# Trunk layer with retention, recurrent branch, merge gates and gated feed-forward

A Trainium2 kernel in Tile, and a series of changes to it. Each change is traced through the code, then its result is given.

`record` describes the whole layer as operations on virtual tiles: projections, retention heads, a recurrent branch, gated merges, and a feed-forward block with a final norm. Each projection but that of the values is a `Job` whose weights and activations are cut into blocks and block sums, split into a rounded F32R part and its remainder, and multiplied on PE into PSUM banks. Vector and scalar operations finish the halves of `d` in `emit` and `done`, while DMAs from SP move weights and DRAM scratch such as `ss_d`, `xb_d` and `x1_d`. `Prog.add` compares each access with the earlier ones on the same base and, where the two conflict, enters the earlier operation in `pred`, except between two PE operations neither of which is marked `side`. `run` repeats the list scheduler `forward`, which gives tiles slots of one SBUF arena of 105 units, and `emit` issues the operations in order of their start times, with semaphores supplied by the framework.

## The inputs

The reference program's inputs, by name, type and shape:

~~~text
x: float32 [1, 1024, 1024]
positions: int32 [1, 1024]
norm1_w: float32 [1, 1024]
w_in: float32 [1, 1024, 7168]
merge_gate_b: float32 [1, 2, 1024]
ret_gn_w: float32 [1, 1024]
w_ret_o: float32 [1, 1024, 1024]
lru_conv_w: float32 [1, 4, 1024]
lru_conv_b: float32 [1, 1024]
lru_w_r: float32 [1, 4, 256, 256]
lru_b_r: float32 [1, 4, 256]
lru_w_i: float32 [1, 4, 256, 256]
lru_b_i: float32 [1, 4, 256]
lru_lambda: float32 [1, 1024]
w_lru_o: float32 [1, 1024, 1024]
w_out: float32 [1, 1024, 1024]
norm2_w: float32 [1, 1024]
ffn_w_up: float32 [1, 1024, 6144]
ffn_conv_w: float32 [1, 3, 3072]
ffn_conv_b: float32 [1, 3072]
ffn_w_down: float32 [1, 3072, 1024]
norm_f_w: float32 [1024]
~~~

## The kernel

This version passes the check below. Parts that the changes do not touch are left out, as marked.

~~~python
import heapq
import math
import sys
from collections import deque
from contextlib import contextmanager
import numpy as np
import concourse.bass as bass
import concourse.tile as tile
from concourse import mybir
from concourse._compat import with_exitstack
F32 = mybir.dt.float32
F32R = mybir.dt.float32r
I32 = mybir.dt.int32
AF = mybir.ActivationFunctionType
ALU = mybir.AluOpType
P = 128
D = 1024
T = 1024
KT = 8
TH = 512
FF = 3072
HEADS = 4
EPS = 1e-6
_PARAMS = [
# ... lines 25 to 28 left out
PCOL = {}
# ... lines 30 to 33 left out
NPAR = _n
C_INVF, C_KDEC, C_GEPS, C_MASK, C_ID = 0, 1, 5, 9, 9 + 512
NCONST = 9 + 512 + 128
def _consts():
    c = np.zeros((P, NCONST), np.float64)
    c[:, C_INVF] = np.tile((10000.0 ** (-(np.arange(64) / 64.0))).astype(np.float32), 2)
# ... lines 40 to 54 left out
def _bits(x, n):
    if x == 0.0:
        return 0.0
    e = math.floor(math.log2(abs(x))) + 1
    s = 2.0 ** (n - e)
    return math.trunc(x * s) / s
def _turn_pieces(scale):
    from fractions import Fraction
    pi = Fraction(314159265358979323846264338327950288419716939937510, 10 ** 50)
# ... lines 64 to 72 left out
class VT:
    __slots__ = ("kind", "shape", "dt", "acc", "real", "slot", "left", "plan", "end", "name", "whole", "tracked", "w",
                 "alt")
    def __init__(self, kind, shape, dt, name):
        self.kind, self.shape, self.dt, self.name = kind, shape, dt, name
        self.acc = []
# ... lines 79 to 84 left out
    def __init__(self, n, long):
        self.n, self.busy, self.long = n, 0, long
        self.free = np.zeros(n)
        self.last = np.zeros((-(-n // 4), 4))
        self.known = {}
    def by(self, w):
        return self.free[:self.n // w * w].reshape(-1, w).max(1)
    def fits(self, w, t):
        if w not in self.known:
            self.known[w] = self.by(w).min()
        return self.known[w] <= t
# ... lines 96 to 111 left out
    def give(self, at, w, t):
        self.free[at:at + w] = t
        self.last.reshape(-1)[at:at + w] = 0.0
        self.known = {}
        self.busy -= w
class Fixed:
    __slots__ = ("real", "shape", "acc", "tracked", "whole", "kind", "dt")
    def __init__(self, real, shape, tracked=True):
        self.real, self.shape, self.tracked = real, tuple(shape), tracked
        self.acc = []
        self.whole = False
        self.kind = self.dt = None
class Ref:
    __slots__ = ("base", "ops", "shape", "box", "dims")
    def __init__(self, base, ops=(), shape=None, box=None, dims=()):
        self.base, self.ops = base, ops
        self.shape = tuple(base.shape) if shape is None else shape
        self.box, self.dims = box, dims
# ... lines 130 to 147 left out
    def bitcast(self, dt):
        return Ref(self.base, self.ops + (("bitcast", dt),), self.shape, self.box, self.dims)
    def alias(self, dt):
        return Ref(self.base, self.ops + (("alias", dt),), self.shape, self.box, self.dims)
    @property
    def dt(self):
        casts = [o[1] for o in self.ops if o[0] in ("bitcast", "alias")]
        return casts[-1] if casts else self.base.dt
    def rearrange(self, pat, **kw):
        return Ref(self.base, self.ops + (("rearrange", pat, kw),), self.shape, self.box or ())
    def view(self, f, n=None):
        return Ref(self.base, self.ops + (("view", f),), self.shape if n is None else (self.shape[0], n), self.box or ())
    def to_broadcast(self, shape):
        return Ref(self.base, self.ops + (("bcast", shape),), tuple(shape), self.box or ())
# ... lines 162 to 178 left out
    def n(self):
        return math.prod(self.shape[1:])
    @property
    def psum(self):
        return self.base.kind in ("g", "a")
def _hit(whole, a, b):
    if whole or not a or not b:
        return True
    return all(x[0] < y[1] and y[0] < x[1] for x, y in zip(a, b))
def _covers(whole, a, b):
    if whole or not a:
        return True
    return bool(b) and all(x[0] <= y[0] and y[1] <= x[1] for x, y in zip(a, b))
# ... lines 192 to 194 left out
TABLES = {AF.Gelu_apprx_tanh: "gelu", AF.Sigmoid: "sig", AF.Tanh: "exp", AF.Exp: "exp", AF.Sqrt: "sqrt",
          AF.Silu: "silu", AF.Sin: "silu"}
class Engine:
    def __init__(self, prog, name):
        self.prog, self.name = prog, name
    def __getattr__(self, how):
        def call(*args, **kw):
            return self.prog.add(self, how, args, kw, sys._getframe(1).f_lineno)
        return call
class Prog:
    CAP = {"u": 0, "sm": 0, "g": 0, "a": 0}
# ... lines 206 to 213 left out
    def add(self, eng, how, args, kw, line):
        o = Op()
        o.i, o.eng, o.how, o.args, o.kw = len(self.ops), eng.name, how, args, kw
        o.start, o.tab, o.dma, o.line = None, None, 0, line
        o.bias = 0.0
        o.side, o.slack, o.floor, o.hold = self.side, self.slack, self.floor, self.hold
        outs, ins = [args[0]], [a for a in args[1:] if isinstance(a, Ref)]
        for k, v in kw.items():
            if isinstance(v, Ref):
                (outs if k == "accum_out" else ins).append(v)
        self.cost(o, how, outs[0].n, outs, ins, args, kw)
        pred, uses = {}, []
        both = [(r, False) for r in ins] + [(r, True) for r in outs]
        both = [(r.base, r.box or (), w) for r, w in both if r.base.tracked]
        for b, box, w in both:
            if isinstance(b, VT) and b not in uses:
                uses.append(b)
            for q, qw, qbox in b.acc:
                if (w or qw) and _hit(b.whole, box, qbox):
                    if q.eng == "PE" and o.eng == "PE":
                        if not (o.side or q.side):
                            continue
                        pred[q.i] = max(pred.get(q.i, 0), q.occ)
                    else:
                        pred[q.i] = max(pred.get(q.i, 0), q.lat)
        for b, box, w in both:
            if w:
                if b.whole and o.eng == "PE":
                    b.acc = [x for x in b.acc if x[0].eng != "PE"]
                else:
                    b.acc = [x for x in b.acc if x[0] is o or not _covers(b.whole, box, x[2])]
            b.acc.append((o, w, box))
        for q in self.after:
            pred[q.i] = max(pred.get(q.i, 0), q.lat)
        self.after = []
        o.pred, o.uses, o.succ = [(self.ops[i], l) for i, l in pred.items()], uses, []
        for q, l in o.pred:
            q.succ.append((o, l))
        if how == "matmul" and self.side is None:
            o.occ = 430.0
        o.side = bool(o.side)
        o.pos = self.t
        if o.eng == "PE":
            self.t += o.occ
        self.ops.append(o)
        return o
# ... lines 260 to 355 left out
    def run(self, caps):
        best = None
        self.prune()
        rng = np.random.default_rng(self.SEED)
        for o in self.ops:
            if o.eng != "PE" and all(v.kind == "u" for v in o.uses):
                o.bias = self.JITTER * rng.random()
        for _ in range(self.ROUNDS):
            try:
                self.forward(caps)
            except RuntimeError as e:
                print(str(e)[:60])
                break
            if best is None or self.span < best[0]:
                best = (self.span, self.order, [(v, v.slot) for o in self.order for v in o.allocs], [
                    (o, o.start, o.allocs) for o in self.order])
            self.blame()
        self.span, self.order, slots, starts = best
        for v, i in slots:
            v.slot = i
        for o, t, a in starts:
            o.start, o.allocs = t, a
        return self.order
# ... lines 379 to 395 left out
    def forward(self, caps):
# ... lines 397 to 403 left out
        STEP = 500.0
# ... lines 405 to 408 left out
        def bin_(t):
            return min(nb - 1, max(0, int((t - base) / STEP)))
# ... lines 411 to 438 left out
        CAPU = caps["u"]
# ... lines 440 to 442 left out
        def logical(t):
            return min(t - slip, main[0].pos + 500.0) if main else t - slip
# ... lines 445 to 517 left out
        while n < total:
# ... lines 519 to 521 left out
            if not events:
                left = [o for o in ops if o.start is None]
                raise RuntimeError(f"stuck: {len(left)} left; " + "; ".join(
                    f"{o.i} {o.eng} {o.how} ls {o.ls:.0f} pos {o.pos:.0f} nleft {nleft[o.i]}" for o in left[:12])
                    + f" free u {places.n - places.busy} g {len(free['g'])} a {len(free['a'])}")
            t = heapq.heappop(events)
            while events and events[0] <= t:
                heapq.heappop(events)
            for e in ("PE", "ACT", "DVE", "SP", "POOL"):
                if clock[e] > t:
                    continue
                while soon[e] and soon[e][0][0] <= t:
                    _, i = heapq.heappop(soon[e])
                    heapq.heappush(ready[e], (ops[i].ls, i))
                pick, key, seen, held = None, 1e18, 0, []
                while ready[e] and seen < self.LOOK:
                    k, i = heapq.heappop(ready[e])
                    held.append((k, i))
                    if k >= key:
                        break
                    o = ops[i]
                    if not can(o, t):
                        continue
                    seen += 1
                    if e == "ACT" and o.tab and o.tab != tab:
                        k += self.SWITCH
# ... lines 548 to 554 left out
                for k, i in held:
                    if pick is None or i != pick.i:
                        heapq.heappush(ready[e], (k, i))
                if pick is not None:
                    idle = 0
                    start(pick, t)
        order.sort(key=lambda o: (o.start, o.i))
        self.order = order
        self.span = max(o.start + o.lat for o in order)
    EAGER = 12000
    EARLY = 20000
    FETCH = 24000
    SEED, JITTER, ROUNDS, STALL, URGE = 4, 400.0, 7, 150.0, 6000.0
    BEGIN = 400
    TILE = 800.0
    LAND = 1900.0
    AHEAD, FIRST = 4, 14
    SPARE = 1
    SWITCH = 12000
    LOOK = 12
    MARGIN = 0.0
    LONG = 1e9
    PACE = 1.02
    def emit(self, engines, make, behind):
        at, sent = {}, []
        for o in self.order:
            if o.line not in at:
                at[o.line] = eval(compile("\n" * (o.line - 1) + "lambda f, a, k: f(*a, **k)", __file__, "eval"))
            for v in o.allocs:
                v.real = make(v)
            for r in (*o.args, *o.kw.values()):
                if isinstance(r, Ref) and any(k[0] == "alias" for k in r.ops) and r.base.alt is None:
                    r.base.alt = make(r.base, F32R)
            real = engines[o.eng]
            args = [a.ap() if isinstance(a, Ref) else a for a in o.args]
            kw = {k: a.ap() if isinstance(a, Ref) else a for k, a in o.kw.items()}
            inst = at[o.line](getattr(real, o.how), args, kw)
            if o.dma and o.eng == "SP" and len(sent) < self.FIRST:
                if len(sent) >= self.AHEAD:
                    behind(inst, sent[-self.AHEAD])
                sent.append(inst)
SMALL = (("par", (P, NPAR)), ("cst", (P, NCONST)), ("st", (P, 16)), ("nst", (P, 7, 8)), ("lt", (P, 2, 8)),
         ("state0", (P, 256)), ("state1", (P, 256)), ("bst", (P, 4, 6)),
         ("mv", (P, 4, 2)), ("rs", (P, 3, 4)), ("rowt", (P, T)),
         ("ones", (P, 1)), ("rcol", (P, 2, 32)), ("rrow", (P, 2, 32)))
PRE = (0, 0, 4, 2)
HALVED = ("w2", "w3", "u0", "u1")
SPILL = (("row", (2, 1, T)), ("og", (KT, P, T)), ("u", (KT, P, T)), ("y", (KT, P, T)), ("sg", (2, KT, P, T)), ("t1", (KT, P, T)),
         ("x1", (T, D)), ("xb", (KT, P, T)), ("td", (3, 4, 2, P, 2, TH)), ("to", (2, 4, 2, P, 2, TH)), ("ff", (3, 8, P, 2, 4, P)), ("rot", (4, P, T)),
         ("ss", (sum(PRE), 2, 2, P, T)), ("v", (2, KT, P, TH)),
         ("kt", (HEADS, 2, 4, P, P)), ("ot", (HEADS, 2, 4, P, 2, P)))
PASSES = ((0, 0), (0, 1), (1, 0))
CAPS = {"u": 105, "sm": 4, "g": 6, "a": 2}
STD_L = 0
STD_U = 0
STD_W = 0
STD_RO = 0
STD_LO = 0
LEAD = 3
LEADU = 4
LEADI = 4
RATE = 3.5
SLACK = 45000.0
FLOOR1 = 26000
HOLD2 = 14000.0
WARM = 8
DUM = 6
UNI = 0
UNU = 1
TSLACK = 8000.0
TURN0, TURNSLACK = 5, 20000.0
TEARLY = 6000.0
RNORM = 0
LATE2 = 2
SQSLACK = 40000.0
PRE_AT = 4
PRE_STEP = 1
DOWN_AT = (5, 7, 9, 11, 13, 15)
SEQ = "g y0 h0 x0 g y1 h1 x1 g y2 h2 x2 g y3 h3 x3 g g g g"
FLAT, PAIR, QUAD = (P, 2 * TH), (P, 2, TH), (P, 2, 2, TH)
class Job:
    def __init__(self, src, op, emit, done=None, post=None, fast=True, pre=None, js=(0, 1, 2, 3), shape=FLAT,
                 fine=False, early=False, pres=None, late=False):
        self.src, self.op, self.emit, self.done, self.post = src, op, emit, done, post
        self.fast, self.pre, self.js, self.shape, self.fine, self.early, self.pres = fast, pre, js, shape, fine, early, pres
        self.late = late
def record(prog, fx):
    V, S, G, PE, SY = (Engine(prog, n) for n in ("DVE", "ACT", "POOL", "PE", "SP"))
    par, cst, st, nst, lt = (fx[n] for n in ("par", "cst", "st", "nst", "lt"))
    rst, bst, mv, rs = fx["rst"], fx["bst"], fx["mv"], fx["rs"]
    row_d, og_d, u_d, y_d, sg_d, t1_d, x1_d, xb_d, td_d, to_d, ff_d, rot_d, ss_d, v_d, kt_d, ot_d = (
        fx[n + "_d"] for n in ("row", "og", "u", "y", "sg", "t1", "x1", "xb", "td", "to", "ff", "rot", "ss", "v", "kt", "ot"))
    x, positions, normf, w_in, w_v, w_ro, w_lo, w_out, w_up, w_dn, w_gate, out, xt = (
        fx[n] for n in ("x", "positions", "normf", "w_in", "w_v", "w_ro", "w_lo", "w_out", "w_up", "w_dn", "w_gate", "out", "xt"))
    ident = cst[:, C_ID:C_ID + P]
    def get(name, shape=(P, TH), dt=F32):
        return Ref(VT("u", shape, dt, name))
    def sm():
        return Ref(VT("sm", (P, P), F32, "sc"))
    def bank(kind="g"):
        return Ref(VT(kind, (P, TH), F32, kind))
    def pc(name, i):
        return par[:, PCOL[name] + i:PCOL[name] + i + 1]
    def cut(t, h):
        if h is None:
            return t
        return t[:, h] if len(t.shape) == 3 else t[:, TH * h:TH * h + TH]
    def ph(d):
        return d.rearrange("p (h c) -> p h c", h=2)
    @contextmanager
    def within(slack, side=False):
        was = prog.slack, prog.side
        prog.slack, prog.side = slack, side
        yield
        prog.slack, prog.side = was
    def split(src, name, here=False):
        hi = get(name + "h", src.shape, F32R)
        lo = src.alias(F32R) if here else get(name + "l", src.shape, F32R)
        S.copy(hi, src)
        V.tensor_sub(lo, src, hi.bitcast(F32))
        return hi, lo
    def blocks(jb):
        raw, blk, sums = {}, {}, []
        def load(m):
            if m not in raw:
                if jb.fine:
                    raw[m] = get("wf"), get("wf")
                    for h in range(2):
                        SY.dma_start(raw[m][h], cut(jb.src(m), h))
                else:
                    raw[m] = get("wr", FLAT)
                    SY.dma_start(raw[m], jb.src(m))
            return raw[m]
        def both(a, b, t, here=False):
            hi, lo = split(t, "w", here)
            blk[a], blk[b] = (hi, lo, 0), (hi, lo, TH)
        def block(nm):
            if nm in blk:
                return blk[nm]
            if nm in ("A11", "A12") or not jb.fast:
                m = int(nm[1]) - 1
                if jb.fine:
                    hi, lo = split(load(m)[int(nm[2]) - 1], "w", True)
                    blk[nm] = hi, lo, 0
                else:
                    both(f"A{m + 1}1", f"A{m + 1}2", load(m), not jb.fast or jb.pres is not None)
            elif jb.pres is not None:
                if nm == "A22":
                    t = get("wf")
                    SY.dma_start(t, cut(jb.src(1), 1))
                    blk[nm] = *split(t, "w", True), 0
                else:
                    i = int(nm[1])
                    p, done = jb.pres
                    if done:
                        v, t = get("wh", FLAT, F32R), get("wr", FLAT, F32R)
                        SY.dma_start(v.bitcast(F32), p[i // 2, 0])
                        SY.dma_start(t.bitcast(F32), p[i // 2, 1])
                        for c, n in ((0, nm), (TH, f"S{i + 1}")):
                            blk[n] = v, t, c
                    else:
                        t = get("wr", FLAT)
                        SY.dma_start(t, p[i // 2, 0])
                        both(nm, f"S{i + 1}", t, True)
            elif nm == "S1":
                r1, r2 = load(0), load(1)
                s = get("ws", FLAT)
                V.tensor_add(cut(s, 0), cut(r2, 0), cut(r2, 1))
                V.tensor_add(cut(s, 1), cut(s, 0), cut(r1, 0))
                sums.append(s)
                both("S1", "S2", s)
            elif nm == "S3":
                r1, r2 = load(0), load(1)
                V.tensor_add(cut(r1, 0), cut(r1, 0), cut(r2, 0))
                V.tensor_add(cut(r1, 1), cut(r1, 1), cut(sums[0], 1))
                both("S3", "S4", r1, True)
            else:
                hi, lo = split(cut(load(1), 1), "w", True)
                blk[nm] = hi, lo, 0
            return blk[nm]
        return block
    back, count, todo = deque(), [0], []
    def advance(budget):
        budget *= max(1, len(back))
        while back and budget > 0:
            prog.floor = 60000.0
            with within(SLACK, True):
                c = next(back[0], None)
            prog.floor = -1e9
            if c is None:
# ... lines 745 to 747 left out
    def drain():
        while back:
            advance(1e9)
    def after(jb):
        g = jb.post() if jb.post is not None else None
        if g is not None:
            back.append(g)
        count[0] += 1
        if todo and count[0] >= PRE_AT and (count[0] - PRE_AT) % PRE_STEP == 0:
            back.append(presum(*todo.pop(0)))
    def mm_std(group):
        made = [(blocks(jb), [get("ua", jb.shape), get("ub", jb.shape)]) for jb in group]
        for h in range(2):
            for jb, (block, d) in zip(group, made):
                ps = [bank(), bank()]
                for k in range(KT):
                    o = jb.op[f"B{k // 4 + 1}{h + 1}", k % 4]
                    for m in range(2):
# ... lines 766 to 784 left out
    def mm_fast(jb):
        block = blocks(jb)
        d = [get("ua", jb.shape), get("ub", jb.shape)]
        X, Y, Z = bank(), bank(), bank()
        def prod(ps, an, bn, first):
            hi, lo, c0 = block(an)
            n = 0
# ... lines 792 to 798 left out
            advance(RATE)
        def keep(ps, m, h, scale=1.0):
            with within(1200.0):
                S.activation(cut(d[m], h), ps, AF.Copy, scale=scale)
        def total(ps, m, h):
            u = cut(d[m], h)
            with within(1200.0):
                (V.tensor_sub if m else V.tensor_add)(u, u, ps)
        def second():
            prod(Y, "A12", "B21", False)
            with within(1500.0):
                jb.emit(0, 0, Y, d[0], 1.0)
# ... lines 811 to 857 left out
    def more_of(*gens):
        for g in gens:
            yield from g
    def run(jobs, lead=0):
        jobs = deque(jobs)
        while jobs:
            jb = jobs.popleft()
            if jb.fast:
                steps = mm_fast(jb)
                if lead and jobs:
                    more = mm_fast(jobs.popleft())
                    for _ in range(lead):
                        next(steps)
                        next(more)
                    for _ in more_of(steps, more):
                        pass
                    lead = 0
                for _ in steps:
                    pass
                continue
            group = [jb]
            while jobs and not jobs[0].fast and jobs[0].op is jb.op:
                group.append(jobs.popleft())
            mm_std(group)
    def pair_src(w, i):
        return lambda m: w[i, m]
    def rstd_of(dst, var, tmp):
        S.activation(tmp, var, AF.Sqrt)
        V.reciprocal(dst, tmp)
        V.tensor_mul(tmp, dst, dst)
        V.tensor_mul(tmp, tmp, var)
        V.tensor_scalar(tmp, tmp, -0.5, 1.5, ALU.mult, ALU.add)
        V.tensor_mul(dst, dst, tmp)
    def put(op, name, jp, made):
        for i in range(2):
            op[name, 2 * jp + i] = made[0][:, i], made[1][:, i]
    def sums_of(fetch, dst, jp):
        b = {(kh, h): fetch(f"B{kh + 1}{h + 1}", jp) for kh in range(2) for h in range(2)}
        yield 1.8
        t = get("ds", PAIR)
        V.tensor_sub(t, b[0, 0], b[0, 1])
        SY.dma_start(dst[0, jp], t)
        yield 1.8
        V.tensor_sub(b[0, 1], b[1, 1], b[0, 1])
        SY.dma_start(dst[2, jp], b[0, 1])
        yield 1.8
        V.scalar_tensor_tensor(b[1, 1], t, -1.0, b[1, 1], ALU.mult, ALU.subtract)
        SY.dma_start(dst[1, jp], b[1, 1])
        yield 1.8
        V.scalar_tensor_tensor(b[1, 0], b[1, 1], -1.0, b[1, 0], ALU.mult, ALU.subtract)
        SY.dma_start(dst[3, jp], b[1, 0])
        yield 1.8
    def presum(src, dst, halved):
        def keep(t, to):
            if halved:
                hi, lo = split(t, "w", True)
                SY.dma_start(to[0], hi.bitcast(F32))
                SY.dma_start(to[1], lo.bitcast(F32))
            else:
                SY.dma_start(to[0], t)
        r1, r2, s = get("wr", FLAT), get("wr", FLAT), get("ws", FLAT)
        SY.dma_start(r1, src(0))
        SY.dma_start(r2, src(1))
        yield 0.6
        V.tensor_add(cut(s, 0), cut(r2, 0), cut(r2, 1))
        yield 0.6
        V.tensor_add(cut(s, 1), cut(s, 0), cut(r1, 0))
        yield 0.6
        V.tensor_add(cut(r1, 0), cut(r1, 0), cut(r2, 0))
        yield 0.6
        V.tensor_add(cut(r1, 1), cut(r1, 1), cut(s, 1))
        yield 0.6
        keep(s, dst[0])
        yield 1.2
        keep(r1, dst[1])
        yield 1.2
    pre_of = {}
    for kind, w, first, n in (("r", w_ro, 0, PRE[0]), ("l", w_lo, 0, PRE[1]), ("w", w_out, 0, PRE[2]),
                              ("u", w_up, STD_U, PRE[3])):
        for i in range(first, first + n):
            d, f = ss_d[len(todo)], f"{kind}{i}" in HALVED
            pre_of[kind, i] = d, f
            todo.append((pair_src(w, i), d, f))
    def sums_from(op, src):
        for i in range(4):
            for jp in range(2):
                t = get("td", PAIR)
                SY.dma_start(t, src[i, jp])
                put(op, f"T{i + 1}", jp, split(t, "b", True))
    def operand(op, fetch, names, here=True):
        for n in names:
            for jp in range(2):
                put(op, n, jp, split(fetch(n, jp), "b", here))
    def of_quads(q):
        return lambda n, jp: q[2 * (int(n[1]) - 1) + jp][:, :, int(n[2]) - 1, :]
    def tsets(op, fetch, own=False):
        for jp in range(2):
            b11, b12, b21, b22 = (fetch(n, jp) for n in ("B11", "B12", "B21", "B22"))
            t1, t2 = get("ts", PAIR), get("ts", PAIR)
            V.tensor_sub(t1, b11, b12)
            put(op, "T1", jp, split(t1, "b"))
            V.scalar_tensor_tensor(t2, t1, -1.0, b22, ALU.mult, ALU.subtract)
            put(op, "T2", jp, split(t2, "b"))
            V.tensor_sub(b12, b22, b12)
            put(op, "T3", jp, split(b12, "b", own))
            V.scalar_tensor_tensor(t2, t2, -1.0, b21, ALU.mult, ALU.subtract)
            put(op, "T4", jp, split(t2, "b", True))
    row, rcol, rrow = {0: fx["rowt"]}, fx["rcol"], fx["rrow"]
    def rows_of(r, side, at):
        with within(None, side):
            V.tensor_copy(rcol[:, at, 0:8], r)
            V.transpose(rrow[:, at], rcol[:, at])
            for a in range(4):
                SY.dma_start(row_d[at].view(lambda d, a=a: d.rearrange("o (t a j) -> a (o t) j", a=4, j=32)[a], T // 4),
                             rrow[32 * a:32 * a + 8, at])
            SY.dma_start(row[0], row_d[at].to_broadcast((P, T)))
    def scaled_split(t, w, name):
        hi, lo = get(name + "h", t.shape, F32R), get(name + "l", t.shape, F32R)
        S.activation(hi, t, AF.Copy, scale=w)
        V.scalar_tensor_tensor(lo, t, w, hi.bitcast(F32), ALU.mult, ALU.subtract)
        return hi, lo
    def rescale(q, ch, name):
        t = q[ch // 2][:, ch % 2]
        V.scalar_tensor_tensor(t, t, pc(name, ch), row[0].rearrange("p (h c) -> p h c", h=2), ALU.mult, ALU.mult)
    def start_transposed():
        if UNI:
            q = {(kh, h, jp): get("xq", PAIR) for h in range(2) for kh in range(2) for jp in range(2)}
            for h in range(2):
                for k in range(KT):
                    t = q[k // 4, h, k % 4 // 2][:, k % 2]
                    SY.dma_start(t, xt[h, k])
# ... lines 989 to 1042 left out
    def rotary_tables():
        MAGIC = 12582912.0
# ... lines 1045 to 1050 left out
        V.tensor_scalar(ang, ang, cst[:, C_INVF:C_INVF + 1], None, ALU.mult)
        def rnd(dst, src, scale=1.0):
            V.tensor_scalar(dst, src, scale, MAGIC, ALU.mult, ALU.add)
            V.tensor_scalar(dst, dst, -MAGIC, None, ALU.add)
# ... lines 1055 to 1071 left out
        p3 = two_pi - p1 - p2
        def wrap(dst):
            rnd(m, dst, 1.0 / two_pi)
            for p in (p1, p2, p3):
                V.scalar_tensor_tensor(dst, m, -p, dst, ALU.mult, ALU.add)
# ... lines 1077 to 1106 left out
        def emit(m, h, src, d, sign):
            t = cut(d, h)
            if func is not None:
                S.activation(t, src, func, scale=sign)
            elif src.psum:
                S.activation(t, src, AF.Copy, scale=sign)
        return emit
    def into(d):
        def done(m, t):
            d[m] = t
        return done
    def store(at):
        def done(m, t):
            SY.dma_start(at(m), t)
        return done
# ... lines 1122 to 1267 left out
    def ret_out(hd, gg):
# ... lines 1269 to 1280 left out
        if hd >= 2:
            yield from sums_of(from_dram(og_d), to_d[0], hd - 2)
    def with_row(done, func=None, bias=None):
        def then(m, t):
            V.tensor_mul(t, t, row[0])
# ... lines 1286 to 1290 left out
        def emit(m, h, src, d, sign):
            t = cut(d, h)
            if scaled:
                S.copy(t, src)
                V.tensor_mul(t, t, cut(row[0], h))
                src = t
            S.activation(t, src, AF.Sigmoid, bias=pc("merge_gate_b", 8 * which + 2 * n + m), scale=sign)
        return emit
    def from_dram(src):
        def fetch(n, jp):
            t = get("bf", PAIR)
            k, h = 4 * (int(n[1]) - 1) + 2 * jp, int(n[2]) - 1
            SY.dma_start(t, src[k:k + 2, :, TH * h:TH * h + TH].rearrange("k p c -> p k c"))
            return t
# ... lines 1305 to 1307 left out
    def times(t, src, sign):
        if sign > 0:
            V.tensor_mul(t, src, t)
        else:
            V.scalar_tensor_tensor(t, src, sign, t, ALU.mult, ALU.mult)
    def ret_o_job(n):
        g = {}
        def emit(m, h, src, d, sign):
            if m not in g:
                g[m] = get("sgl", FLAT)
                SY.dma_start(g[m], sg_d[0, 2 * n + m])
            times(cut(g[m], h), src, sign)
# ... lines 1320 to 1324 left out
        def emit(m, h, src, d, sign):
            if m not in g:
                g[m] = get("sgl", PAIR)
                SY.dma_start(g[m], ph(sg_d[1, 2 * n + m]))
                SY.dma_start(q[:, m], ph(t1_d[2 * n + m]))
            times(cut(g[m], h), src, sign)
# ... lines 1331 to 1373 left out
    jobs = []
    def add(i, emit, done=None, post=None):
        fast = len(jobs) >= STD_L
        jobs.append(Job(pair_src(w_in, i), h1 if fast or UNI else h1u, emit, done, post, fast=fast, fine=not jobs and not fast,
                        early=not UNI and fast and LEADI > 0 and len(jobs) < STD_L + 2))
# ... lines 1379 to 1416 left out
    SY.dma_start(par[:, 8:NPAR], fx["params"][:, 8:NPAR])
    SY.dma_start(cst, fx["consts"])
    prog.hold = 0.0
    start_transposed()
    prog.hold = HOLD2
    with within(None, True):
        lru_constants()
        for _ in rotary_tables():
# ... lines 1425 to 1435 left out
    h2, h2u = {}, {}
    x1q, x1w, x1s = {}, [], []
    def h2_steps():
        quad = of_quads(x1w)
        t1, t2 = {}, {}
        for kh in range(2):
            for jp in range(2):
                names = (("B11", "B12") if STD_U else ("B11",)) if kh == 0 else ("B21", "B22")
                for n in names:
                    put(h2, n, jp, split(quad(n, jp), "h"))
                if kh == 0:
                    t1[jp] = get("ts", PAIR)
                    V.tensor_sub(t1[jp], quad("B11", jp), quad("B12", jp))
                    put(h2, "T1", jp, split(t1[jp], "b"))
                else:
                    b12, b21, b22 = (quad(n, jp) for n in ("B12", "B21", "B22"))
                    t = t1[jp]
                    V.scalar_tensor_tensor(t, t, -1.0, b22, ALU.mult, ALU.subtract)
                    put(h2, "T2", jp, split(t, "b"))
                    V.tensor_sub(b12, b22, b12)
                    put(h2, "T3", jp, split(b12, "b", True))
                    V.scalar_tensor_tensor(t, t, -1.0, b21, ALU.mult, ALU.subtract)
                    put(h2, "T4", jp, split(t, "b", True))
                yield
    h2steps = h2_steps()
    def out_job(n):
        q = x1q[n] = get("x1q", QUAD)
        seen = set()
        def emit(m, h, src, d, sign):
            k = 2 * n + m
            if not x1s:
                x1s.append(get("x1s", PAIR))
            if not seen:
                x1w.append(get("x1w", QUAD) if n == 3 else q)
            if m not in seen:
                seen.add(m)
                SY.dma_start(q[:, m], xt[:, k].rearrange("h p c -> p h c"))
            t = q[:, m, h]
            (V.tensor_add if sign > 0 else V.tensor_sub)(t, t, src)
            with within(TEARLY, True):
                SY.dma_start(xb_d[k, :, TH * h:TH * h + TH], t)
                acc = x1s[0][:, h]
                z = get("x1z") if h in x1s[1:] else acc
                S.activation(z, t, AF.Square)
                if h in x1s[1:]:
                    V.tensor_add(acc, acc, z)
                x1s.append(h)
            with within(TEARLY + 2000.0):
                S.activation(x1w[n][:, m, h], t, AF.Copy, scale=pc("norm2_w", k))
        def done(m, d):
            if m == 1:
                with within(TEARLY + 2000.0):
                    next(h2steps)
        return Job(pair_src(w_out, n), mop, emit, done, fast=n < 4 - STD_W, js=(0, 1, 3, 2), shape=PAIR,
                   pres=pre_of.get(("w", n)))
    def turn(t):
        a, b = get("x1t", FLAT), get("x1r", FLAT)
        SY.dma_start(a.rearrange("p (k i) -> p k i", k=KT), xb_d[:, :, P * t:P * t + P].rearrange("k p i -> p k i"))
        V.transpose(b.view(lambda z: z.rearrange("p (c k j) -> p k c j", c=4, k=KT), FLAT[1]),
                    a.view(lambda z: z.rearrange("p (k c i) -> p k c i", k=KT, c=4), FLAT[1]))
        for i in range(4):
            SY.dma_start(x1_d[P * t:P * t + P, 256 * i:256 * i + 256].rearrange("(c i) r -> i c r", c=4),
                         b[32 * i:32 * i + 32].rearrange("i (c r) -> i c r", c=4))
    mop = {}
    operand(mop, of_quads(mixq), ("B11", "B21", "B22", "B12")[:4 if STD_W else 3], STD_W == 4)
    if STD_W < 4:
        tsets(mop, of_quads(mixq))
    run([out_job(n) for n in range(4)], LEAD)
    drain()
    with within(TSLACK, True):
        a, r, v, ps = nst[:, 0, 0:8], nst[:, 4, 0:8], nst[:, 5, 0:8], bank("a")[:, 0:8]
        for t in range(8):
            PE.matmul(ps[:, t:t + 1], x1s[0][:, t // 4, P * (t % 4):P * (t % 4) + P], fx["ones"], start=True, stop=True)
        V.tensor_scalar(v, ps, 1.0 / D, EPS, ALU.mult, ALU.add)
        rstd_of(r, v, a)
    rows_of(nst[:, 4, :], True, 1)
    def post_ff(i, gv):
        g, kh, kk = i // 8, (i % 8) // 4, i % 4
        c, src = get("gc", FLAT), gv[0]
        S.activation(c, src, AF.Identity, bias=pc("ffn_conv_b", i), scale=pc("ffn_conv_w", 48 + i))
        for s in (1, 2):
            V.scalar_tensor_tensor(c[:, s:], src[:, :T - s], pc("ffn_conv_w", 24 * (2 - s) + i), c[:, s:],
                                   ALU.mult, ALU.add)
        S.activation(c, c, AF.Gelu_apprx_tanh)
        V.tensor_mul(c, c, gv[1])
        SY.dma_start(ff_d[g, :, :, kh, kk, :].rearrange("t p c -> p t c"), c.rearrange("p (t c) -> p t c", t=8))
    def down_of(g):
        def fetch(n, jp):
            t = get("dw", PAIR)
            k, c = 8 * g + 4 * (int(n[1]) - 1) + 2 * jp, int(n[2]) - 1
            SY.dma_start(t, w_dn[k:k + 2, :, TH * c:TH * c + TH].rearrange("k p c -> p k c"))
            return t
        return fetch
    def emit_row(m, h, src, d, sign):
        t = cut(d, h)
        S.copy(t, src)
        V.tensor_mul(t, t, cut(row[0], h))
    def up_job(i):
        gv = {}
        def post():
            with within(6000.0):
                post_ff(i, gv)
            if TURN0 <= i < TURN0 + 8:
                with within(TURNSLACK, True):
                    turn(i - TURN0)
            if i in DOWN_AT:
                g, jp = divmod(DOWN_AT.index(i), 2)
                return sums_of(down_of(g), td_d[g], jp)
        plain = False
        return Job(pair_src(w_up, i), h2u if plain else h2, emit_row if plain else emit_as(),
                   with_row(into(gv)) if UNU else into(gv), post, fast=i >= STD_U, early=i < STD_U + 2 and not UNU, pres=pre_of.get(("u", i)),
                   late=LATE2 > 0 and UNU and i < 2)
    run([up_job(i) for i in range(FF // P)], LEADU)
    drain()
    def rows(t, m):
        return slice(512 * m + 128 * t, 512 * m + 128 * t + 128)
    def down_job(g, t):
        x1, fin = {}, {}
        def fetch(m):
            if m not in x1:
                x1[m] = get("x1", FLAT)
                SY.dma_start(x1[m], x1_d[rows(t, m), :])
            return x1[m]
        def pre(m, h, d):
            V.tensor_add(cut(d, h), cut(d, h), cut(fetch(m), h))
        def emit(m, h, src, d, sign):
            if src.psum:
                (V.tensor_add if sign > 0 else V.tensor_sub)(cut(d, h), cut(fetch(m), h), src)
            if g < 2:
                return
            j = bank("a")
            a, b, v, w, y, z = (nst[:, i, 2 + m:3 + m] for i in range(6))
            S.activation(j, cut(d, h), AF.Square, accum_out=a if h == m else b)
            if h == m:
                V.tensor_scalar(a, a, 1.0 / D, EPS, ALU.mult, ALU.add)
            else:
                S.activation(w, b, AF.Sqrt, bias=a, scale=1.0 / D)
                V.scalar_tensor_tensor(v, b, 1.0 / D, a, ALU.mult, ALU.add)
                V.reciprocal(y, w)
                V.scalar_tensor_tensor(w, y, v, y, ALU.mult, ALU.mult)
                V.scalar_tensor_tensor(z, w, -3.0, y, ALU.add, ALU.mult)
            if m not in fin:
                fin[m] = get("fin", FLAT)
            V.tensor_mul(cut(fin[m], h), cut(d, h), cut(nf, h))
        def done(m, d):
            if g < 2:
                SY.dma_start(x1_d[rows(t, m), :], d)
                return
            z = nst[:, 5, 2 + m:3 + m]
            for c in (m, 1 - m):
                o, to = cut(fin[m], c), out[rows(t, m), TH * c:TH * c + TH]
                if c == m:
                    S.activation(o, o, AF.Copy, scale=z)
                else:
                    V.tensor_scalar(o, o, z, None, ALU.mult)
                (S if c == m and t == 3 else SY).dma_start(to, o)
        return Job(lambda m: ff_d[g, 4 * m + t].rearrange("p k j c -> p (k j c)"), dop[g], emit, done, pre=pre)
    dop = [{} for _ in range(3)]
    for g in range(3):
        operand(dop[g], down_of(g), ("B11", "B21", "B22"))
        sums_from(dop[g], td_d[g])
        if g == 2:
            nf = get("nf", FLAT)
            SY.dma_start(nf, normf.to_broadcast((P, D)))
            V.tensor_scalar(nf, nf, -0.5, None, ALU.mult)
        run([down_job(g, t) for t in range(4)])
@with_exitstack
def tile_trunk_layer(ctx, tc, x, positions, params, consts, normf, w_in, w_v, w_ro, w_lo,
                     w_out, w_up, w_dn, w_gate, xt, out):
    nc = tc.nc
    pool = ctx.enter_context(tc.tile_pool(name="sb", bufs=1))
    pps = ctx.enter_context(tc.tile_pool(name="ps", bufs=1, space=bass.MemoryType.PSUM))
    pdr = ctx.enter_context(tc.tile_pool(name="dr", bufs=1, space=bass.MemoryType.DRAM))
    fx = {}
    for n, shape in SMALL:
        fx[n] = Ref(Fixed(pool.tile(list(shape), F32, tag=n, name=n), shape))
    fx["rst"] = [fx.pop("state0"), fx.pop("state1")]
    for n, shape in SPILL:
        fx[n + "_d"] = Ref(Fixed(pdr.tile(list(shape), F32, tag=n, name=n + "_d"), shape))
    for n, a in (("x", x), ("positions", positions), ("params", params), ("consts", consts), ("normf", normf),
                 ("w_in", w_in), ("w_v", w_v), ("w_ro", w_ro), ("w_lo", w_lo), ("w_out", w_out), ("w_up", w_up),
                 ("w_dn", w_dn), ("w_gate", w_gate), ("xt", xt), ("out", out)):
        fx[n] = Ref(Fixed(a, a.shape, False))
    base = -(-nc._sbuf_addr_for_side("left") // 64) * 64
    nc.alloc_sbuf_tensor("arena", (P, CAPS["u"] * TH), F32, align_bytes=64)
    prog = Prog()
    record(prog, fx)
    prog.run(CAPS)
    count = {}
    def make(v, dt=None):
        dt = dt or v.dt
        name = v.name if dt is v.dt else v.name + "r"
        count[name] = count.get(name, 0) + 1
        if v.kind == "u":
            return nc.alloc_sbuf_tensor_at(f"{name}_{count[name]}", list(v.shape), dt, offset=base + v.slot * TH * 4).ap()
        p = pps if v.whole else pool
        return p.tile(list(v.shape), v.dt, tag=f"{v.kind}{v.slot}", name=f"{name}_{count[name]}")
    def behind(inst, first):
        tc.add_manual_dep(inst.ins, first.ins.name,
                          mybir.DependencyInfo(mybir.DependencyClass.Sync, mybir.DependencyReason.DATA),
                          reason="the loads that PE needs first are not to share the queues with all others")
    with tc.manual_schedule():
        prog.emit({"DVE": nc.vector, "ACT": nc.scalar, "POOL": nc.gpsimd, "PE": nc.tensor, "SP": nc.sync}, make, behind)
def _pairs(w, cols):
    s = np.stack([w[:, np.asarray(c)] for c in cols]).reshape(len(cols), 2, 4, P, 2, P)
    return np.ascontiguousarray(s.transpose(0, 4, 3, 1, 2, 5)).reshape(len(cols), 2, P, 8 * P)
# ... lines 1642 to 1677 left out
def kernel(**inputs):
# ... lines 1679 to 1682 left out
    args = {n: nc.dram_tensor(n, v.shape, mybir.dt.from_np(v.dtype), kind="ExternalInput").ap()
            for n, v in arrays.items()}
    y = nc.dram_tensor("out", (T, D), F32, kind="ExternalOutput").ap()
# ... lines 1686 to 1690 left out
~~~

## The check

Each version is built for the chip and then run in the instruction-level simulator with its race detector on. The run must end, and the outputs must be finite and agree with the reference within bounds. A version can fail by a data race (a PSUM bank conflict among them), a semaphore race, a deadlock, NaN or inf, wrong values, a read of memory that it has not written, or a refusal by the build. The simulator fills memory that was never written with NaN and refuses most reads of bytes that still belong to an earlier tile. Tile gives a tile its slot at its first write; tiles of one tag take their slots in the order in which the code first writes them, while other ready work may be reordered; a deadlock over slots is found when the kernel is built.

## Change 1, to the kernel above

~~~diff
--- before.py
+++ after.py
@@ -564,7 +564,7 @@
     EAGER = 12000
     EARLY = 20000
     FETCH = 24000
-    SEED, JITTER, ROUNDS, STALL, URGE = 4, 400.0, 7, 150.0, 6000.0
+    SEED, JITTER, ROUNDS, STALL, URGE = 6, 400.0, 7, 150.0, 6000.0
     BEGIN = 400
     TILE = 800.0
     LAND = 1900.0
@@ -1462,32 +1462,38 @@
         q = x1q[n] = get("x1q", QUAD)
         seen = set()
         def emit(m, h, src, d, sign):
-            k = 2 * n + m
-            if not x1s:
-                x1s.append(get("x1s", PAIR))
-            if not seen:
-                x1w.append(get("x1w", QUAD) if n == 3 else q)
             if m not in seen:
                 seen.add(m)
-                SY.dma_start(q[:, m], xt[:, k].rearrange("h p c -> p h c"))
-            t = q[:, m, h]
+                SY.dma_start(q[:, m], xt[:, 2 * n + m].rearrange("h p c -> p h c"))
+            t = q[:, m] if h is None else q[:, m, h]
             (V.tensor_add if sign > 0 else V.tensor_sub)(t, t, src)
-            with within(TEARLY, True):
-                SY.dma_start(xb_d[k, :, TH * h:TH * h + TH], t)
-                acc = x1s[0][:, h]
-                z = get("x1z") if h in x1s[1:] else acc
-                S.activation(z, t, AF.Square)
-                if h in x1s[1:]:
-                    V.tensor_add(acc, acc, z)
-                x1s.append(h)
-            with within(TEARLY + 2000.0):
-                S.activation(x1w[n][:, m, h], t, AF.Copy, scale=pc("norm2_w", k))
         def done(m, d):
+            if m == 0:
+                x1w.append(get("x1w", QUAD) if n == 3 else q)
+            if n < 3:
+                if m == 1:
+                    with within(TEARLY, True):
+                        squares(n)
+                    with within(TEARLY + 2000.0):
+                        for i in range(2):
+                            S.activation(q[:, i], q[:, i], AF.Copy, scale=pc("norm2_w", 2 * n + i))
+                        next(h2steps)
+                return
+            S.activation(x1w[n][:, m], q[:, m], AF.Copy, scale=pc("norm2_w", 2 * n + m))
             if m == 1:
-                with within(TEARLY + 2000.0):
-                    next(h2steps)
+                next(h2steps)
         return Job(pair_src(w_out, n), mop, emit, done, fast=n < 4 - STD_W, js=(0, 1, 3, 2), shape=PAIR,
                    pres=pre_of.get(("w", n)))
+    def squares(n):
+        q = x1q[n]
+        SY.dma_start(xb_d[2 * n:2 * n + 2].rearrange("m p c -> p m c"), q.rearrange("p m h c -> p m (h c)"))
+        for m in range(2):
+            t = get("x1s", FLAT)
+            S.activation(t, q[:, m].rearrange("p h c -> p (h c)"), AF.Square)
+            if x1s:
+                V.tensor_add(x1s[0], x1s[0], t)
+            else:
+                x1s.append(t)
     def turn(t):
         a, b = get("x1t", FLAT), get("x1r", FLAT)
         SY.dma_start(a.rearrange("p (k i) -> p k i", k=KT), xb_d[:, :, P * t:P * t + P].rearrange("k p i -> p k i"))
@@ -1503,9 +1509,10 @@
     run([out_job(n) for n in range(4)], LEAD)
     drain()
     with within(TSLACK, True):
+        squares(3)
         a, r, v, ps = nst[:, 0, 0:8], nst[:, 4, 0:8], nst[:, 5, 0:8], bank("a")[:, 0:8]
         for t in range(8):
-            PE.matmul(ps[:, t:t + 1], x1s[0][:, t // 4, P * (t % 4):P * (t % 4) + P], fx["ones"], start=True, stop=True)
+            PE.matmul(ps[:, t:t + 1], x1s[0][:, P * t:P * t + P], fx["ones"], start=True, stop=True)
         V.tensor_scalar(v, ps, 1.0 / D, EPS, ALU.mult, ALU.add)
         rstd_of(r, v, a)
     rows_of(nst[:, 4, :], True, 1)
@@ -1550,7 +1557,7 @@
     def rows(t, m):
         return slice(512 * m + 128 * t, 512 * m + 128 * t + 128)
     def down_job(g, t):
-        x1, fin = {}, {}
+        x1, fin = {}, set()
         def fetch(m):
             if m not in x1:
                 x1[m] = get("x1", FLAT)
@@ -1574,16 +1581,14 @@
                 V.reciprocal(y, w)
                 V.scalar_tensor_tensor(w, y, v, y, ALU.mult, ALU.mult)
                 V.scalar_tensor_tensor(z, w, -3.0, y, ALU.add, ALU.mult)
-            if m not in fin:
-                fin[m] = get("fin", FLAT)
-            V.tensor_mul(cut(fin[m], h), cut(d, h), cut(nf, h))
+            V.tensor_mul(cut(d, h), cut(d, h), cut(nf, h))
         def done(m, d):
             if g < 2:
                 SY.dma_start(x1_d[rows(t, m), :], d)
                 return
             z = nst[:, 5, 2 + m:3 + m]
             for c in (m, 1 - m):
-                o, to = cut(fin[m], c), out[rows(t, m), TH * c:TH * c + TH]
+                o, to = cut(d, c), out[rows(t, m), TH * c:TH * c + TH]
                 if c == m:
                     S.activation(o, o, AF.Copy, scale=z)
                 else:
~~~

The change sets `SEED` to 6, moves `out_job`'s `xb_d` store, squaring and `norm2_w` scaling from `emit` into `done` and `squares`, and replaces the `fin` tile with in-place products in `d`. Two things are to be checked: whether `squares(n)` always reads `q` before the `norm2_w` scaling overwrites it, and whether no partial sum in `cut(d, h)` is needed after `V.tensor_mul` overwrites it.

`done` calls `squares(n)` at `m == 1` for n = 0, 1, 2 and only then records the two `S.activation(q[:, i], q[:, i], AF.Copy, ...)`. `squares` records a DMA of all of `q` to `xb_d` and one `AF.Square` per row m. For each scaling write, `add` walks `b.acc` of the same tile and enters the DMA and the square of that row in `pred`, so both reads come first. For n = 3 the scaling writes a separate `x1w` tile, and `squares(3)` after `drain()` reads an unscaled `q`. `SEED` changes `o.bias` only; these edges are made in `add`.

In `down_job` with g = 2, `cut(d, h)` already holds the `x1` rows plus the product, put there by `pre` or by `emit`. `AF.Square` reads it, and the multiply has an edge to that read. `z` then comes from `nst` columns alone. A half with `x1` mixed in is no partial sum for another output, and the `emit` of the merge gates likewise overwrites its half in place. Of `d`, `done` needs only the product, so both places hold.

Verdict: it passes the check.

Result: the version passed the check.

## Change 2, to the kernel above

This one passes the check and is taken as given; a later change starts from it.

~~~diff
--- before.py
+++ after.py
@@ -564,7 +564,7 @@
     EAGER = 12000
     EARLY = 20000
     FETCH = 24000
-    SEED, JITTER, ROUNDS, STALL, URGE = 4, 400.0, 7, 150.0, 6000.0
+    SEED, JITTER, ROUNDS, STALL, URGE = 6, 400.0, 7, 150.0, 6000.0
     BEGIN = 400
     TILE = 800.0
     LAND = 1900.0
@@ -1550,7 +1550,7 @@
     def rows(t, m):
         return slice(512 * m + 128 * t, 512 * m + 128 * t + 128)
     def down_job(g, t):
-        x1, fin = {}, {}
+        x1, fin = {}, set()
         def fetch(m):
             if m not in x1:
                 x1[m] = get("x1", FLAT)
@@ -1574,16 +1574,14 @@
                 V.reciprocal(y, w)
                 V.scalar_tensor_tensor(w, y, v, y, ALU.mult, ALU.mult)
                 V.scalar_tensor_tensor(z, w, -3.0, y, ALU.add, ALU.mult)
-            if m not in fin:
-                fin[m] = get("fin", FLAT)
-            V.tensor_mul(cut(fin[m], h), cut(d, h), cut(nf, h))
+            V.tensor_mul(cut(d, h), cut(d, h), cut(nf, h))
         def done(m, d):
             if g < 2:
                 SY.dma_start(x1_d[rows(t, m), :], d)
                 return
             z = nst[:, 5, 2 + m:3 + m]
             for c in (m, 1 - m):
-                o, to = cut(fin[m], c), out[rows(t, m), TH * c:TH * c + TH]
+                o, to = cut(d, c), out[rows(t, m), TH * c:TH * c + TH]
                 if c == m:
                     S.activation(o, o, AF.Copy, scale=z)
                 else:
~~~

## Change 3, on top of change 1

~~~diff
--- before.py
+++ after.py
@@ -627,8 +627,8 @@
 RNORM = 0
 LATE2 = 2
 SQSLACK = 40000.0
-PRE_AT = 4
-PRE_STEP = 1
+PRE_AT = 8
+PRE_STEP = 2
 DOWN_AT = (5, 7, 9, 11, 13, 15)
 SEQ = "g y0 h0 x0 g y1 h1 x1 g y2 h2 x2 g y3 h3 x3 g g g g"
 FLAT, PAIR, QUAD = (P, 2 * TH), (P, 2, TH), (P, 2, 2, TH)
@@ -706,14 +706,14 @@
                 else:
                     i = int(nm[1])
                     p, done = jb.pres
+                    t = get("wr", FLAT)
                     if done:
-                        v, t = get("wh", FLAT, F32R), get("wr", FLAT, F32R)
-                        SY.dma_start(v.bitcast(F32), p[i // 2, 0])
-                        SY.dma_start(t.bitcast(F32), p[i // 2, 1])
+                        v = get("wh", FLAT)
+                        SY.dma_start(v, p[i // 2, 0])
+                        SY.dma_start(t, p[i // 2, 1])
                         for c, n in ((0, nm), (TH, f"S{i + 1}")):
-                            blk[n] = v, t, c
+                            blk[n] = v.alias(F32R), t.alias(F32R), c
                     else:
-                        t = get("wr", FLAT)
                         SY.dma_start(t, p[i // 2, 0])
                         both(nm, f"S{i + 1}", t, True)
             elif nm == "S1":
~~~

The change sets `PRE_AT` to 8 and `PRE_STEP` to 2, and loads halved sums into F32 tiles `v` and `t` that the matmuls read through `alias(F32R)`. Two things are to be checked: whether the build accepts and orders PE reads through the F32R alias after DMA writes through the F32 tile, and whether every `presum` has filled `ss_d` before `block` loads from it.

The halved sums now land in `v = get("wh", FLAT)`, an F32 tile that the DMA writes under its own name. The matmuls receive `v.alias(F32R)`. For a Ref with an alias, `emit` runs `r.base.alt = make(r.base, F32R)`, and `make` allocates a second tensor, `whr`, at the same slot offset. `add` does place the matmul behind the DMA, since both share one base, but no operation ever writes `whr`. In `split` with `here` the alias is the output of `V.tensor_sub`; here the bytes belong to `wh` when PE reads them as `whr`, and that read is refused. `t` has the same fault under `wrr`, but it is index 1 of the triple and `PASSES` opens with `(0, 0)`. The bits at that address are the right ones; what refuses the read is the simulator's ownership rule.

The presums are queued at counts 8 to 18. At least sixteen jobs precede `out_job`, and `drain()` precedes `up_job`, so `ss_d` is filled. The run ends at the read of `whr`.

Verdict: it reads memory that it has not written, or goes out of bounds.

Result: the version read memory that it had not written, or went out of bounds.

~~~text
RuntimeError: Attempt to read data for sbuf tensor whr_1_6955 (id: 989) accessed memory that's potentially conflicting with
  - wh_157_6747 (line 1635, id: 957)
~~~

## Change 4, on top of change 2

~~~diff
--- before.py
+++ after.py
@@ -597,11 +597,9 @@
          ("state0", (P, 256)), ("state1", (P, 256)), ("bst", (P, 4, 6)),
          ("mv", (P, 4, 2)), ("rs", (P, 3, 4)), ("rowt", (P, T)),
          ("ones", (P, 1)), ("rcol", (P, 2, 32)), ("rrow", (P, 2, 32)))
-PRE = (0, 0, 4, 2)
-HALVED = ("w2", "w3", "u0", "u1")
 SPILL = (("row", (2, 1, T)), ("og", (KT, P, T)), ("u", (KT, P, T)), ("y", (KT, P, T)), ("sg", (2, KT, P, T)), ("t1", (KT, P, T)),
          ("x1", (T, D)), ("xb", (KT, P, T)), ("td", (3, 4, 2, P, 2, TH)), ("to", (2, 4, 2, P, 2, TH)), ("ff", (3, 8, P, 2, 4, P)), ("rot", (4, P, T)),
-         ("ss", (sum(PRE), 2, 2, P, T)), ("v", (2, KT, P, TH)),
+         ("ss", (12, 2, P, T)), ("v", (2, KT, P, TH)),
          ("kt", (HEADS, 2, 4, P, P)), ("ot", (HEADS, 2, 4, P, 2, P)))
 PASSES = ((0, 0), (0, 1), (1, 0))
 CAPS = {"u": 105, "sm": 4, "g": 6, "a": 2}
@@ -627,8 +625,9 @@
 RNORM = 0
 LATE2 = 2
 SQSLACK = 40000.0
-PRE_AT = 4
-PRE_STEP = 1
+PRE = (0, 0, 4, 2)
+PRE_AT = 8
+PRE_STEP = 2
 DOWN_AT = (5, 7, 9, 11, 13, 15)
 SEQ = "g y0 h0 x0 g y1 h1 x1 g y2 h2 x2 g y3 h3 x3 g g g g"
 FLAT, PAIR, QUAD = (P, 2 * TH), (P, 2, TH), (P, 2, 2, TH)
@@ -705,17 +704,9 @@
                     blk[nm] = *split(t, "w", True), 0
                 else:
                     i = int(nm[1])
-                    p, done = jb.pres
-                    if done:
-                        v, t = get("wh", FLAT, F32R), get("wr", FLAT, F32R)
-                        SY.dma_start(v.bitcast(F32), p[i // 2, 0])
-                        SY.dma_start(t.bitcast(F32), p[i // 2, 1])
-                        for c, n in ((0, nm), (TH, f"S{i + 1}")):
-                            blk[n] = v, t, c
-                    else:
-                        t = get("wr", FLAT)
-                        SY.dma_start(t, p[i // 2, 0])
-                        both(nm, f"S{i + 1}", t, True)
+                    t = get("wr", FLAT)
+                    SY.dma_start(t, jb.pres[i // 2])
+                    both(nm, f"S{i + 1}", t, True)
             elif nm == "S1":
                 r1, r2 = load(0), load(1)
                 s = get("ws", FLAT)
@@ -907,14 +898,7 @@
         V.scalar_tensor_tensor(b[1, 0], b[1, 1], -1.0, b[1, 0], ALU.mult, ALU.subtract)
         SY.dma_start(dst[3, jp], b[1, 0])
         yield 1.8
-    def presum(src, dst, halved):
-        def keep(t, to):
-            if halved:
-                hi, lo = split(t, "w", True)
-                SY.dma_start(to[0], hi.bitcast(F32))
-                SY.dma_start(to[1], lo.bitcast(F32))
-            else:
-                SY.dma_start(to[0], t)
+    def presum(src, dst):
         r1, r2, s = get("wr", FLAT), get("wr", FLAT), get("ws", FLAT)
         SY.dma_start(r1, src(0))
         SY.dma_start(r2, src(1))
@@ -922,22 +906,19 @@
         V.tensor_add(cut(s, 0), cut(r2, 0), cut(r2, 1))
         yield 0.6
         V.tensor_add(cut(s, 1), cut(s, 0), cut(r1, 0))
+        SY.dma_start(dst[0], s)
         yield 0.6
         V.tensor_add(cut(r1, 0), cut(r1, 0), cut(r2, 0))
         yield 0.6
         V.tensor_add(cut(r1, 1), cut(r1, 1), cut(s, 1))
+        SY.dma_start(dst[1], r1)
         yield 0.6
-        keep(s, dst[0])
-        yield 1.2
-        keep(r1, dst[1])
-        yield 1.2
     pre_of = {}
     for kind, w, first, n in (("r", w_ro, 0, PRE[0]), ("l", w_lo, 0, PRE[1]), ("w", w_out, 0, PRE[2]),
                               ("u", w_up, STD_U, PRE[3])):
         for i in range(first, first + n):
-            d, f = ss_d[len(todo)], f"{kind}{i}" in HALVED
-            pre_of[kind, i] = d, f
-            todo.append((pair_src(w, i), d, f))
+            pre_of[kind, i] = ss_d[len(todo)]
+            todo.append((pair_src(w, i), ss_d[len(todo)]))
     def sums_from(op, src):
         for i in range(4):
             for jp in range(2):
~~~

The change removes `HALVED`, has `presum` store unsplit sums in a reshaped `ss_d` that `block` splits on loading, and starts the presums at `PRE_AT` 8 with `PRE_STEP` 2. Two things are to be checked: whether each `ss_d` entry is fully written before a job with `pres` loads it, and whether `s` and `r1` hold their final sums when their stores are recorded.

Presums join `back` at counts 8, 10, 12 and 14 for `w0` to `w3`, and at 16 and 18 for `u0` and `u1`. Eight gate jobs fill `sg_d`, and `ret_o_job` and the job that reads `sg_d[1, 2 * n + m]` add four each, so at least sixteen jobs come before `out_job`. The last `w` generator has at least two jobs left; it asks for 5 x 0.6 = 3.0, and each product grants 3.5 times the length of `back`. The `u` generators have ended at the latest by the `drain()` that stands between the out jobs and the up jobs. Each one stores two whole FLAT tiles, `dst[0]` and `dst[1]`, and `block` loads index `i // 2`, 0 for `S1` and 1 for `S3`. Six of the twelve rows are used, and `add` ties each load to its store.

Half 0 of `s` is the sum of the halves of `r2`; half 1 adds half 0 of `r1`, still unchanged. The store of `s` follows, and later lines only read `s`. Both halves of `r1` are then summed before `SY.dma_start(dst[1], r1)`. The stores carry final sums, so both places hold.

Verdict: it passes the check.

Result: the version passed the check.
